# A change to a kernel

A Trainium2 kernel in Tile. Each change is traced through the code before it is run; then its result is given, and at the end why.

## The inputs

From the reference program:

~~~python
D_MODEL = 2048
BATCH = 1
SEQ = 256
DEPTH = 2
N_EVEN = (DEPTH + 1) // 2
N_ODD = DEPTH // 2
D_FF = 4096
GDN_HEADS = 8
GDN_DK = 128
GDN_DV = 128
GDN_QK_W = GDN_HEADS * GDN_DK
GDN_V_W = GDN_HEADS * GDN_DV
CONV_K = 4
CHUNK = 64
POOL_WINDOWS = (2, 4, 8, 16)
POOL_GROUPS = 4
POOL_W = D_MODEL // 2
POOL_GROUP_W = POOL_W // POOL_GROUPS
EVEN_IN = 2 * GDN_QK_W + 2 * GDN_V_W + 2 * GDN_HEADS + POOL_W
EVEN_MIX = GDN_V_W + POOL_W
MLA_HEADS = 16
Q_LORA = 512
KV_LORA = 512
NOPE = 128
ROPE = 64
V_HEAD = 128
QK_HEAD = NOPE + ROPE
ODD_IN = Q_LORA + KV_LORA + ROPE
ROPE_THETA = 10000.0
Q_BLOCK = 128
EPS = 1e-6
kernel_name = 'hybrid_gdn_pool_mla_macaron'
~~~

The reference program's inputs, by name, type and shape:

~~~text
x: float32 [1, 256, 2048]
positions: int32 [1, 256]
ffn1_norm: float32 [2, 2048]
ffn1_w_gate: float32 [2, 2048, 4096]
ffn1_w_up: float32 [2, 2048, 4096]
ffn1_w_down: float32 [2, 4096, 2048]
mix_norm: float32 [2, 2048]
ffn2_norm: float32 [2, 2048]
ffn2_w_gate: float32 [2, 2048, 4096]
ffn2_w_up: float32 [2, 2048, 4096]
ffn2_w_down: float32 [2, 4096, 2048]
hyb_w_in: float32 [1, 2048, 5136]
gdn_conv: float32 [1, 4, 3072]
gdn_a_log: float32 [1, 8]
gdn_dt_bias: float32 [1, 8]
gdn_out_norm: float32 [1, 128]
pool_w: float32 [1, 4, 256, 256]
pool_scale: float32 [1, 1024]
hyb_w_out: float32 [1, 2048, 2048]
mla_w_in: float32 [1, 2048, 1088]
mla_q_norm: float32 [1, 512]
mla_kv_norm: float32 [1, 512]
mla_w_q_up: float32 [1, 512, 3072]
mla_w_kv_up: float32 [1, 512, 4096]
mla_q_head_norm: float32 [1, 192]
mla_k_head_norm: float32 [1, 192]
mla_w_out: float32 [1, 2048, 2048]
~~~

## The kernel

This version passes the check below.

~~~python
from contextlib import ExitStack
import numpy as np
import concourse.bass as bass
import concourse.tile as tile
from concourse import bass_utils, mybir
from concourse._compat import with_exitstack
F32 = mybir.dt.float32
F32R = mybir.dt.float32r
BF16 = mybir.dt.bfloat16
I32 = mybir.dt.int32
AF = mybir.ActivationFunctionType
ALU = mybir.AluOpType
AX = mybir.AxisListType
PSUM = bass.MemoryType.PSUM
P = 128
S = 256
D = 2048
KT = 16
DFF = 4096
NF = 32
EPS = 1e-6
EXTRA = 64
APART = 528
SINGLE = (16, 0)
VALUES = (48, 48)
GH = 8
MH = 16
NEG = -1e30
TWO_PI = 6.283185307179586
C1 = 6.28125
C2 = float(np.float32(1.93500518798828125e-3))
C3 = TWO_PI - C1 - C2
MAGIC = 12582912.0
PI_LO = 3.1415925
CG = ["sgt", "tri", "m16", "m32", "m64", "bd16", "e16", "neg"]
GDN_BANKS = 4, 4
MLA_BANKS = 4, 4
LAG = 1500.0
POOL_ORDER = [6, 7, 4, 5, 2, 3, 0, 1]
LN_EXP = "natural_log_exp_and_others"
SILU = "silu_and_others"
class Chains:
    def __init__(self):
        self.clock = 0.0
        self.live = []
    def spawn(self, gen, after=(), delay=0.0):
        c = dict(gen=gen, wake=self.clock + delay, after=list(after), done=False)
        self.live.append(c)
        return c
    def poll(self):
        for c in list(self.live):
            if c["done"] or c["wake"] > self.clock or not all(a["done"] for a in c["after"]):
                continue
            try:
                r = next(c["gen"])
                if isinstance(r, (list, tuple)):
                    c["after"], c["wake"] = list(r), self.clock
                else:
                    c["after"], c["wake"] = [], self.clock + r
            except StopIteration:
                c["done"] = True
                self.live.remove(c)
    def wait(self, ready):
        while not ready():
            ws = [c["wake"] for c in self.live if all(a["done"] for a in c["after"])]
            self.clock = max(self.clock, min(ws))
            self.poll()
class LateList:
    def __init__(self, get, n):
        self.get, self.n = get, n
    def __len__(self):
        return self.n
    def __getitem__(self, k):
        return self.get(k)
class Builder:
    def __init__(self, ctx, tc, ins, out):
        self.ctx, self.tc, self.nc, self.i, self.out = ctx, tc, tc.nc, ins, out
        self.act_set = None
        self.last_table = None
        pool = lambda name, bufs, **kw: ctx.enter_context(tc.tile_pool(name=name, bufs=bufs, **kw))
        self.cst = pool("cst", 1)
        self.xp = pool("xp", 1)
        self.wp = pool("wp", 4)
        self.tp = pool("tp", 2)
        self.ps = pool("ps", 1, space=PSUM)
        self.n = 0
        self.recent = list(range(8))
        self.ch = Chains()
    def nm(self, s):
        self.n += 1
        return f"{s}_{self.n}"
    def behind(self, inst, earlier):
        dep = mybir.DependencyInfo(mybir.DependencyClass.NoSync, mybir.DependencyReason.DATA)
        self.tc.add_manual_dep(inst.ins, earlier.ins.name, dep, reason="issue order")
    def table(self, which, out, in_, func, **kw):
        nc = self.nc
        if which != self.act_set:
            ld = nc.scalar.preload_act_table_set(which)
            if self.last_table is not None:
                self.behind(ld, self.last_table)
            self.last_table = ld
            self.act_set = which
        a = nc.scalar.activation(out, in_, func, **kw)
        self.behind(a, self.last_table)
        self.last_table = a
        return a
    def banks(self, mm, aux):
        recent = self.recent
        self.bank = {"mm": sorted(range(mm), key=recent.index), "aux": sorted(range(8 - aux, 8), key=recent.index)}
    def psum(self, tag):
        q = self.bank[tag]
        q.append(q.pop(0))
        self.recent.remove(q[-1])
        self.recent.append(q[-1])
        return self.ps.tile([P, 512], F32, tag=f"bank{q[-1]}", name=self.nm(tag))
    def tmp(self, shape, tag, bufs=2, dtype=F32):
        return self.tp.tile(shape, dtype, tag=tag, bufs=bufs, name=self.nm(tag))
    def split_hi_lo(self, dst, src, scale=None):
        nc = self.nc
        if scale is None:
            nc.scalar.copy(dst[:, 0, :], src)
            nc.vector.tensor_tensor(dst[:, 1, :], src, dst[:, 0, :].bitcast(F32), op=ALU.subtract)
        else:
            nc.scalar.activation(dst[:, 0, :], src, AF.Copy, scale=scale)
            nc.vector.scalar_tensor_tensor(
                dst[:, 1, :], src, scale, dst[:, 0, :].bitcast(F32), op0=ALU.mult, op1=ALU.subtract
            )
    def raw_tile(self):
        return self.wp.tile([P, 2048], F32, tag="raw", bufs=3, name=self.nm("raw"))
    def weight_tiles(self):
        return [self.wp.tile([P, 1024 + EXTRA], F32R, tag=tag, bufs=4, name=self.nm(tag)) for tag in ("whi", "wlo")]
    def split(self, hi, lo, src):
        self.last_cast = self.nc.scalar.copy(hi, src)
        self.nc.vector.tensor_tensor(lo, src, hi.bitcast(F32), op=ALU.subtract)
    def piece(self, raw, h, side):
        hi, lo = (t[:, c : c + 1024] for t, c in zip(self.weight_tiles(), side))
        self.split(hi, lo, raw[:, h : h + 1024])
        return hi, lo
    def couple(self, t):
        return t[:, 0 : 2 * APART].rearrange("p (u c) -> p u c", u=2)[:, :, 0:512]
    def both(self, raw, h):
        hi, lo = (self.couple(t) for t in self.weight_tiles())
        self.split(hi, lo, raw[:, h : h + 1024].rearrange("p (u c) -> p u c", u=2))
        return [(hi[:, u, :], lo[:, u, :]) for u in (1, 0)]
    def paired_weights(self, slabs):
        for ap in slabs:
            for c in range(0, ap.shape[1], 2048):
                raw = self.raw_tile()
                self.nc.sync.dma_start(raw, ap[:, c : c + 2048])
                for h in (0, 1024):
                    yield self.both(raw, h)
    def mm(self, out, lhsT, rhs, start=True, stop=True):
        n = int(np.prod(rhs.shape[1:]))
        rate = 4 if rhs.dtype == F32 or (rhs.dtype == F32R and n < 256) else 1
        self.ch.clock += max(n * rate, 64) / 2.4
        return self.nc.tensor.matmul(out, lhsT, rhs, start=start, stop=stop)
    def step(self, ps, ws, act, first, last, turn=False):
        whole = act.rearrange("p a t -> p (a t)")
        def high():
            for o, (hi, lo) in zip(ps, ws):
                self.last_mm = self.mm(o, hi, whole, start=first, stop=last and turn)
        def low():
            for o, (hi, lo) in list(zip(ps, ws))[::-1]:
                self.last_mm = self.mm(o[:, 0:S], lo, act[:, 0, :], start=False, stop=last and not turn)
        for f in ((low, high) if turn else (high, low)):
            f()
    def pair(self, stream, acts, turn=False):
        K = len(acts)
        ps = [self.psum("mm") for _ in range(2)]
        for k in range(K):
            if k % 4 == 0:
                pieces = next(stream)
            c = slice(k % 4 * P, k % 4 * P + P)
            self.ch.wait(lambda: acts[k] is not None)
            last = k == K - 1
            self.step(ps, [(hi[:, c], lo[:, c]) for hi, lo in pieces], acts[k], k == 0, last, turn and last)
            self.ch.poll()
        return ps
    def lone(self, slab, acts):
        raw = self.raw_tile()
        self.nc.sync.dma_start(raw, slab)
        ps = self.psum("mm")
        for k in range(KT):
            if k % 8 == 0:
                hi, lo = self.piece(raw, 128 * k, SINGLE)
            c = slice(k % 8 * P, k % 8 * P + P)
            self.step([ps], [(hi[:, c], lo[:, c])], acts[k], k == 0, k == KT - 1)
            self.ch.poll()
        return ps
    def joined(self, out, ps, R):
        self.nc.scalar.copy(out, ps[:, S : 2 * S])
        self.nc.vector.tensor_tensor(out, ps[:, 0:S], out, op=ALU.add)
        self.nc.vector.tensor_tensor(out, out, R, op=ALU.mult)
    def mm3(self, ps, wh, wl, act, first, last):
        self.mm(ps[:, 0:256], wh, act[:, 0, :], start=first, stop=False)
        self.mm(ps[:, 0:256], wh, act[:, 1, :], start=False, stop=False)
        self.mm(ps[:, 0:256], wl, act[:, 0, :], start=False, stop=last)
    def squares(self, dst, src):
        nc = self.nc
        sq = self.tmp([P, dst.shape[2]], f"sqf{dst.shape[2]}", 2)
        nc.scalar.square(sq, src)
        nc.scalar.square(dst[:, 0, :], src)
        nc.gpsimd.tensor_tensor(dst[:, 1, :], sq, dst[:, 0, :].bitcast(F32), op=ALU.subtract)
    def total(self, out, which, sq):
        self.mm(out, which, sq[:, 0, :], start=True, stop=False)
        self.mm(out, which, sq[:, 1, :], start=False, stop=True)
    def rsqrt(self, out, ss, scale, newton, tag="rs"):
        nc = self.nc
        shp = [out.shape[0], int(np.prod(out.shape[1:]))]
        eps = self.eps[: shp[0], :]
        if not newton:
            self.table(LN_EXP, out, ss, AF.Ln, scale=scale, bias=eps)
            self.table(LN_EXP, out, out, AF.Exp, scale=-0.5)
            return
        ln = self.tmp(shp, tag + "l", 1)
        self.table(LN_EXP, ln, ss, AF.Ln, scale=scale, bias=eps)
        r = self.tmp(shp, tag + "r", 1)
        m = self.tmp(shp, tag + "m", 1)
        self.table(LN_EXP, r, ln, AF.Exp, scale=-0.5)
        nc.vector.tensor_scalar(m, ss, scale, EPS, op0=ALU.mult, op1=ALU.add)
        nc.vector.tensor_tensor(m, m, r, op=ALU.mult)
        nc.vector.tensor_tensor(m, m, r, op=ALU.mult)
        nc.vector.tensor_scalar(m, m, -0.5, 1.5, op0=ALU.mult, op1=ALU.add)
        nc.vector.tensor_tensor(out, r, m, op=ALU.mult)
    def token_major(self, r, out):
        ps = self.psum("aux")
        for t in range(2):
            self.nc.tensor.matmul(ps[:, t : t + 1], r[:, t * P : t * P + P], self.ident[:, 0:1], start=True, stop=True)
        self.nc.vector.tensor_copy(out, ps[:, 0:2])
        return out
    def constants(self, gain):
        nc = self.nc
        self.ca = self.cst.tile([P, 2, P], F32, name="ca")
        self.gains = self.cst.tile([P, 6, KT], F32, name="gains")
        self.eps = self.cst.tile([P, 1], F32, name="eps")
        self.ident, self.ones = self.ca[:, 0, :], self.ca[:, 1, :]
        self.ones_r = self.cst.tile([P, P], F32R, name="ones_r")
        nc.vector.memset(self.eps, EPS)
        nc.scalar.dma_start(self.gains, self.i["gains"])
        self.warm_up()
        self.begin_norm(gain)
        self.x = []
    def warm_up(self):
        z = self.tmp([P, S], "sq")
        self.nc.vector.memset(z, 0.0)
        self.banks(7, 1)
        ps = self.psum("aux")
        for n in range(8):
            self.nc.tensor.matmul(ps[:, 0:S], z[:, 0:P], z, start=n == 0, stop=n == 7)
    def load_rest(self):
        self.nc.sync.dma_start(self.ca, self.i["ca"])
        last = self.last_cast
        self.behind(self.nc.scalar.copy(self.ones_r, self.ones), last)
        for d in range(KT):
            self.feed_squares(d, d < 6, last)
    def begin_norm(self, gain):
        self.gain = gain
        self.xg = [None] * KT
        self.acc = self.tmp([P, S], "acc", 1)
    def feed_parts(self, d):
        t = self.xp.tile([P, 2, S], F32R, tag=f"xg{d}", name=self.nm("xg"))
        self.split_hi_lo(t, self.x[d], self.gains[:, self.gain, d : d + 1])
        self.xg[d] = t
    def feed_squares(self, d, pool, earlier=None):
        nc = self.nc
        eng = nc.gpsimd if pool else nc.vector
        dst = self.acc if d == 0 else self.tmp([P, S], "sq")
        if pool:
            eng.tensor_tensor(dst, self.x[d], self.x[d], op=ALU.mult)
        else:
            a = nc.scalar.square(dst, self.x[d])
            if earlier is not None:
                self.behind(a, earlier)
        if d > 0:
            eng.tensor_tensor(self.acc, self.acc, dst, op=ALU.add)
    def feed_norm(self, d):
        self.feed_parts(d)
        self.feed_squares(d, d < KT - 2)
    def end_norm(self, after):
        ps = self.psum("aux")
        m = self.nc.tensor.matmul(ps[:, :S], self.ones, self.acc, start=True, stop=True)
        self.behind(m, after)
        R = self.tp.tile([P, S], F32, tag="R", bufs=1, name=self.nm("R"))
        self.rsqrt(R, ps[:, :S], 1.0 / D, True)
        return R
    def add_residual(self, d, ps, half):
        x = self.x[d]
        for c in (slice(S, 2 * S), slice(0, S)):
            if half:
                self.nc.vector.scalar_tensor_tensor(x, ps[:, c], 0.5, x, op0=ALU.mult, op1=ALU.add)
            else:
                self.nc.vector.tensor_tensor(x, ps[:, c], x, op=ALU.add)
    def project(self, slabs, acts, half, after):
        st = self.paired_weights([slabs[d] for d in range(KT // 2)])
        for d in range(0, KT, 2):
            for e, ps in enumerate(self.pair(st, acts)):
                self.add_residual(d + e, ps, half)
                after(d + e)
    def ffn(self, wgu, wd, after, start=False):
        nc, tc = self.nc, self.tc
        with tc.tile_pool(name=self.nm("gp"), bufs=1) as gp:
            self.banks(6, 2)
            xg = self.xg
            def opening():
                ps = [[self.psum("mm") for _ in range(2)] for _ in range(2)]
                for c in range(4):
                    x = self.xp.tile([P, 4, S], F32, tag=f"x{c}", name=f"x{c}")
                    self.x += [x[:, k, :] for k in range(4)]
                    raw = self.raw_tile()
                    tiles = [self.weight_tiles() for _ in range(2)]
                    n = 2 if c == 0 else 4
                    for k0 in range(0, 4, n):
                        nc.sync.dma_start(x[:, k0 : k0 + n, :], self.i["x"][:, 4 * c + k0 : 4 * c + k0 + n, :])
                        cols = slice(P * k0, P * (k0 + n))
                        quad = lambda t: t.rearrange("p (u c) -> p u c", u=2)[:, :, cols]
                        for f in range(2):
                            nc.sync.dma_start(quad(raw[:, 1024 * f : 1024 * f + 1024]), quad(wgu[f][:, 1024 * c : 1024 * c + 1024]))
                        for m in range(k0, k0 + n):
                            self.feed_parts(4 * c + m)
                        ws = []
                        for f in range(2):
                            hi, lo = (self.couple(t)[:, :, cols] for t in tiles[f])
                            self.split(hi, lo, quad(raw[:, 1024 * f : 1024 * f + 1024]))
                            ws.append([(hi[:, u, :], lo[:, u, :]) for u in (1, 0)])
                        for m in range(n):
                            d = 4 * c + k0 + m
                            w = slice(P * m, P * m + P)
                            for f in range(2):
                                last = d == KT - 1
                                self.step(ps[f], [(hi[:, w], lo[:, w]) for hi, lo in ws[f]], xg[d], d == 0, last, last and f == 1)
                self.load_rest()
                return ps
            def gated(pg, pu):
                t, u = (gp.tile([P, S], F32, tag=n, bufs=3, name=self.nm(n)) for n in ("t", "u"))
                self.joined(t, pg, R)
                self.table(SILU, t, t, AF.Silu)
                self.joined(u, pu, R)
                nc.vector.tensor_tensor(u, u, t, op=ALU.mult)
                gt = gp.tile([P, 2, S], F32R, name=self.nm("g"))
                self.split_hi_lo(gt, u)
                return gt
            early = opening() if start else []
            st = self.paired_weights([wgu[f] for f in range(len(early), NF)])
            g, R = [], None
            if early:
                R = self.end_norm(self.last_mm)
            for f in range(NF):
                ps = early.pop(0) if early else self.pair(st, xg, R is None)
                if R is None:
                    R = self.end_norm(self.last_mm)
                g.append(gated(*ps))
            self.project(wd, g, True, after)
    def store(self, d):
        self.nc.scalar.dma_start(self.out[:, d, :], self.x[d])
def gdn(b, after):
    nc, tc, i, ch, mm = b.nc, b.tc, b.i, b.ch, b.mm
    tt = nc.vector.tensor_tensor
    stt = nc.vector.scalar_tensor_tensor
    ts_ = nc.vector.tensor_scalar
    blk = [slice(0, P), slice(P, 2 * P)]
    flat = lambda t: t.rearrange("p a s -> p (a s)")
    with tc.tile_pool(name="ga", bufs=1) as ga, tc.tile_pool(name="gd", bufs=1) as gp:
        b.banks(*GDN_BANKS)
        grid = ["nx", "y"] + [f"h{k}" for k in range(4, 8)] + [f"U{k}" for k in range(4)]
        tl = lambda shape, tag, bufs=1, dtype=F32: (ga if tag in grid else gp).tile(
            shape, dtype, tag=tag, bufs=bufs, name=b.nm(tag))
        par = tl([P, 144], "par")
        nc.scalar.dma_start(par, i["gpar"])
        cw = par[:, 0:96].rearrange("p (c k) -> p c k", k=4)
        alog, dtb = par[:, 96:112], par[:, 112:128]
        onorm, pscale = par[:, 128:129], par[:, 129:137]
        raw = tl([P, KT, 16], "cb", 2)
        nc.scalar.dma_start(raw, i["wab"])
        wab = tl([P, KT, 2, 16], "h7", 1, F32R)
        nc.scalar.copy(wab[:, :, 0, :], raw)
        tt(wab[:, :, 1, :], raw, wab[:, :, 0, :].bitcast(F32), op=ALU.subtract)
        cg = tl([P, len(CG), P], "cg")
        nc.scalar.dma_start(cg, i["cg"])
        C = {n: cg[:, k, :] for k, n in enumerate(CG)}
        mask2 = tl([P, 2, P], "mask2", 1, BF16)
        for t in range(2):
            nc.scalar.copy(mask2[:, t, :], C["neg"])
        identb = tl([P, P], "identb", 1, BF16)
        nc.scalar.copy(identb, b.ident)
        xg = b.xg
        st = b.paired_weights([i["wgi"][u] for u in range(20)])
        R = None
        def units():
            nonlocal R
            ps = b.pair(st, xg, R is None)
            if R is None:
                R = b.end_norm(b.last_mm)
            return ps
        def conv(cts):
            cb = tl([P, 2, 260], "cb", 2)
            y = tl([P, 2, S], "y", 4)
            for u, (ct, ps) in enumerate(zip(cts, units())):
                nc.gpsimd.memset(cb[:, u, 0:3], 0.0)
                b.joined(cb[:, u, 3:259], ps, R)
                nc.scalar.activation(y[:, u, :], cb[:, u, 0:S], AF.Copy, scale=cw[:, ct, 0:1])
                for j in range(1, 4):
                    stt(y[:, u, :], cb[:, u, j : j + S], cw[:, ct, j : j + 1], y[:, u, :], op0=ALU.mult, op1=ALU.add)
            return y
        sm = lambda tag: tl([P, 2, 8], tag)
        ab, na, e1, u1, l1 = (tl([P, 2, 16], n) for n in ("ab", "na", "e1", "u1", "l1"))
        g, beta, nbeta, ea = (sm(n) for n in ("g", "beta", "nbeta", "ea"))
        eab = tl([P, 16], "eab")
        eAs, neB = tl([P, 8], "eAs"), tl([P, 8], "neB")
        eA = eab[:, 0:8]
        def gates():
            pab = b.psum("aux")
            for k in range(KT):
                mm(pab[0:32, :], flat(wab[:, k]), flat(xg[k]), start=k == 0, stop=k == KT - 1)
            sab = tl([32, 512], "dec", 2)
            nc.vector.tensor_copy(sab, pab[0:32, :])
            yield 2 * LAG
            Rt = b.token_major(R, tl([P, 2], "Rt"))
            ps = b.psum("aux")
            for t in range(2):
                c = slice(16 * t, 16 * t + 16)
                for a in range(2):
                    mm(ps[:, c], sab[:, S * a + P * t : S * a + P * t + P], C["e16"][0:32, 0:16], start=a == 0, stop=a == 1)
            for t in range(2):
                ts_(ab[:, t, :], ps[:, 16 * t : 16 * t + 16], Rt[:, t : t + 1], None, op0=ALU.mult)
            tt(ab[:, :, 0:8], ab[:, :, 0:8], dtb.rearrange("p (t h) -> p t h", t=2), op=ALU.add)
            ts_(na, ab, -1.0, None, op0=ALU.mult)
            tt(na, na, ab, op=ALU.min)
            b.table(LN_EXP, e1, na, AF.Exp)
            ts_(u1, e1, 1.0, None, op0=ALU.add)
            b.table(LN_EXP, l1, u1, AF.Ln)
            b.table(LN_EXP, ea, alog.rearrange("p (t h) -> p t h", t=2), AF.Exp)
            ts_(u1, u1, -1.0, None, op0=ALU.add)
            tt(u1, e1, u1, op=ALU.subtract)
            tt(l1, l1, u1, op=ALU.add)
            ts_(u1, ab, 0.0, None, op0=ALU.max)
            tt(u1, u1, l1, op=ALU.add)
            stt(g, u1[:, :, 0:8], -1.0, ea, op0=ALU.mult, op1=ALU.mult)
            ts_(na, ab, 0.0, None, op0=ALU.min)
            tt(na, na, l1, op=ALU.subtract)
            b.table(LN_EXP, beta, na[:, :, 8:16], AF.Exp)
            ts_(nbeta, beta, -1.0, None, op0=ALU.mult)
            yield 6 * LAG
            ps = b.psum("aux")
            mm(ps[:, 0:8], C["sgt"], g[:, 0, :])
            mm(ps[:, 8:16], C["tri"], g[:, 1, :])
            b.table(LN_EXP, eab, ps[:, 0:16], AF.Exp)
            ts_(eAs, eA, P ** -0.5, None, op0=ALU.mult)
            ts_(neB, eab[:, 8:16], -1.0, None, op0=ALU.mult)
        at, s21 = [None] * GH, [None] * GH
        nX = tl([P, 16, P], "nx")
        dec = [None] * GH
        def decay(h):
            tg = tl([P, 2, P], "tg", 2)
            for t in range(2):
                nc.scalar.activation(tg[:, t, :], C["tri"], AF.Copy, scale=g[:, t, h : h + 1])
            yield LAG
            ps = b.psum("aux")
            mm(ps[:, 0:S], C["sgt"], flat(tg), start=True, stop=False)
            mm(ps[:, 0:S], identb, flat(mask2), start=False, stop=True)
            mm(ps[:, S : S + P], b.ones, tg[:, 1, :])
            d = tl([P, 4, P], "dec", 2)[:, 0:3, :]
            b.table(LN_EXP, flat(d), ps[:, 0 : 3 * P], AF.Exp)
            dec[h] = d
        def keys(h, y):
            sqs = [tl([P, 2, S], "sq", 2, F32R), tl([P, 2, S], f"U{h % 4}", 1, F32R)]
            for u in range(2):
                b.squares(sqs[u], y[:, u, :])
            yield 3 * LAG
            ps = b.psum("aux")
            for u in range(2):
                b.total(ps[:, S * u : S * u + S], b.ones_r, sqs[u])
            rs = tl([P, 2, S], f"h{4 + h % 3}")
            b.rsqrt(flat(rs), ps, 1.0, False)
            tt(flat(y), flat(y), flat(rs), op=ALU.mult)
            dc = ch.spawn(decay(h), after=[gate_chain])
            yield [dc]
            yield 2 * LAG
            k, d = y[:, 1, :], dec[h]
            p0 = b.psum("aux")
            mm(p0, k[:, blk[0]], flat(y))
            p1 = b.psum("aux")
            mm(p1[:, 0:S].rearrange("p (a j) -> p a j", a=2), k[:, blk[1]], y[:, :, blk[1]])
            a = tl([P, 3, P], f"at{h}")
            hb = 2 * h
            stt(nX[:, hb, :], p0[:, 2 * P : 3 * P], nbeta[:, 0, h : h + 1], d[:, 0, :], op0=ALU.mult, op1=ALU.mult)
            stt(a[:, 0, :], p0[:, 0:P], P ** -0.5, d[:, 0, :], op0=ALU.mult, op1=ALU.mult)
            stt(a[:, 1, :], p0[:, P : 2 * P], eAs[:, h : h + 1], d[:, 2, :], op0=ALU.mult, op1=ALU.mult)
            s = tl([P, P], f"s21{h}")
            nc.scalar.activation(s, p0[:, 3 * P : 4 * P], AF.Copy, scale=eA[:, h : h + 1])
            stt(nX[:, hb + 1, :], p1[:, P : 2 * P], nbeta[:, 1, h : h + 1], d[:, 1, :], op0=ALU.mult, op1=ALU.mult)
            stt(a[:, 2, :], p1[:, 0:P], P ** -0.5, d[:, 1, :], op0=ALU.mult, op1=ALU.mult)
            at[h], s21[h] = a, s
        gate_chain = None
        key_chains = []
        for p in range(GH // 2):
            ys = []
            for h in (2 * p, 2 * p + 1):
                ch.wait(lambda: len(key_chains) < 4 or key_chains[h - 4]["done"])
                ys.append(conv((h, GH + h)))
                if gate_chain is None:
                    gate_chain = ch.spawn(gates())
            for y in ys:
                b.table(SILU, flat(y), flat(y), AF.Silu)
            ch.wait(lambda: all(c["done"] for c in key_chains))
            for y, h in zip(ys, (2 * p, 2 * p + 1)):
                key_chains.append(ch.spawn(keys(h, y), delay=3 * LAG))
        T, U = [None] * 4, [None] * 4
        sel = []
        def base():
            raw = b.raw_tile()
            nc.sync.dma_start(raw, flat(i["sel"]))
            for k in range(4):
                t = tl([P, 4, P], "y", 4, F32R)
                nc.scalar.copy(flat(t), raw[:, 512 * k : 512 * k + 512])
                sel.append(t)
            xd = tl([P, 16, 16], "cb", 2)
            for d in range(8):
                r = slice(16 * d, 16 * d + 16)
                nc.sync.dma_start(xd[r, :, :], nX[r, :, r])
            U16 = tl([P, 16, 16], "cb", 2)
            nc.vector.tensor_copy(U16, C["e16"][:, None, 0:16].to_broadcast([P, 16, 16]))
            xs = tl([P, 2, S], "dec", 2, F32R)
            b.split_hi_lo(xs, flat(xd))
            yield 8 * LAG
            for r in range(15):
                ps = b.psum("aux")
                b.total(ps[:, 0:256], sel[r // 4][:, r % 4, :], xs)
                xr = ps[:, 0:256].rearrange("p (a j) -> p a j", j=16)[:, :, r + 1 : 16]
                tm = tl([P, 16, 16], "tg", 2)
                tt(tm[:, :, r + 1 : 16], xr, U16[:, :, r : r + 1].to_broadcast([P, 16, 15 - r]), op=ALU.mult)
                tt(U16[:, :, r + 1 : 16], U16[:, :, r + 1 : 16], tm[:, :, r + 1 : 16], op=ALU.add)
                yield LAG
            for k in range(4):
                T[k] = tl([P, 4, P], f"h{4 + k}")
                U[k] = tl([P, 4, P], f"U{k}")
                for a in range(4):
                    tt(U[k][:, a, :].rearrange("p (d j) -> p d j", j=16),
                       U16[:, 4 * k + a : 4 * k + a + 1, :].to_broadcast([P, 8, 16]),
                       C["bd16"].rearrange("p (d j) -> p d j", j=16), op=ALU.mult)
                yield LAG
        def transposed(dst, src):
            ps = b.psum("aux")
            for a in range(4):
                nc.tensor.transpose(ps[:, a * P : a * P + P], src[:, a, :], b.ident)
                ch.clock += P / 2.4
            nc.scalar.copy(flat(dst), ps)
        def doubling(k):
            zz = tl([P, 4, P], "y", 4)
            yield LAG * (k + 1)
            transposed(T[k], U[k])
            for lvl in ("m16", "m32", "m64"):
                yield 2 * LAG
                ps = b.psum("aux")
                for a in range(4):
                    mm(ps[:, a * P : a * P + P], nX[:, 4 * k + a, :], T[k][:, a, :])
                tt(zz, ps.rearrange("p (a j) -> p a j", a=4), C[lvl][:, None, :].to_broadcast([P, 4, P]), op=ALU.mult)
                yield 2 * LAG
                ps = b.psum("aux")
                for a in range(4):
                    mm(ps[:, a * P : a * P + P], zz[:, a, :], U[k][:, a, :])
                tt(flat(U[k]), ps, flat(U[k]), op=ALU.add)
                if lvl != "m64":
                    yield 2 * LAG
                    transposed(T[k], U[k])
        bc = ch.spawn(base(), after=key_chains)
        doubles = [ch.spawn(doubling(k), after=[bc]) for k in range(4)]
        z = []
        for h in range(0, GH, 2):
            for e, ps in enumerate(units()):
                t = tl([P, 272], f"z{h + e}")[:, 0:S]
                b.joined(t, ps, R)
                z.append(t)
        for h in range(GH):
            b.table(SILU, z[h], z[h], AF.Silu)
        o = [None] * GH
        def head(h, v):
            pt = b.psum("aux")
            for t in range(2):
                nc.tensor.transpose(pt[:, t * P : t * P + P], v[:, blk[t]], b.ident)
                ch.clock += P / 2.4
            vb = tl([P, 2, P], "vb", 2)
            nc.scalar.copy(flat(vb), pt[:, 0:S])
            yield LAG
            hb = 2 * h
            u_ = [U[hb // 4][:, hb % 4 + t, :] for t in range(2)]
            uu = tl([P, 3, P], "uu", 2)
            ps = b.psum("aux")
            mm(ps[:, 0:P], u_[0], vb[:, 0, :])
            nc.scalar.activation(uu[:, 0, :], ps[:, 0:P], AF.Copy, scale=beta[:, 0, h : h + 1])
            yield LAG
            ps = b.psum("aux")
            mm(ps[:, 0:P], s21[h], uu[:, 0, :])
            stt(uu[:, 2, :], ps[:, 0:P], neB[:, h : h + 1], vb[:, 1, :], op0=ALU.mult, op1=ALU.add)
            yield LAG
            ps = b.psum("aux")
            mm(ps[:, 0:P], u_[1], uu[:, 2, :])
            nc.scalar.activation(uu[:, 1, :], ps[:, 0:P], AF.Copy, scale=beta[:, 1, h : h + 1])
            yield LAG
            po = b.psum("aux")
            mm(po[:, 0:S], uu[:, 0, :], flat(at[h][:, 0:2, :]), start=True, stop=False)
            mm(po[:, P:S], uu[:, 1, :], at[h][:, 2, :], start=False, stop=True)
            sq = tl([P, 2, S], "osq", 2, F32R)
            b.squares(sq, po[:, 0:S])
            og = tl([P, S], "og", 2)
            tt(og, po[:, 0:S], z[h], op=ALU.mult)
            yield LAG
            pq = b.psum("aux")
            b.total(pq[:, 0:S], b.ones_r, sq)
            rs = tl([P, S], "dif", 2)
            b.rsqrt(rs, pq[:, 0:S], 1.0 / P, False)
            stt(og, og, onorm, rs, op0=ALU.mult, op1=ALU.mult)
            t = oa[:, h] if h < 4 else tl([P, 2, S], f"h{h}", 1, F32R)
            b.split_hi_lo(t, og)
            o[h] = t
        ch.wait(lambda: all(c["done"] for c in doubles))
        oa = tl([P, 4, 2, S], "nx", 1, F32R)
        heads = []
        for p in range(GH // 2):
            y = conv((2 * GH + 2 * p, 2 * GH + 2 * p + 1))
            b.table(SILU, flat(y), flat(y), AF.Silu)
            for e in range(2):
                prev = heads[-2:-1]
                heads.append(ch.spawn(head(2 * p + e, y[:, e, :]), after=prev, delay=4 * LAG))
        cnt = tl([P, 4, 16], "cnt")
        nc.scalar.dma_start(cnt, i["cnt"])
        nu = 0
        def wpool():
            raw = b.raw_tile()
            nc.sync.dma_start(raw, i["wpool"])
            for h in (0, 1024):
                yield b.piece(raw, h, SINGLE)
        pw = wpool()
        pt = [None] * GH
        def pooled(gi, df, whi, wlo):
            for n in range(2):
                ps = b.psum("aux")
                for k in range(2):
                    c = ((3 - gi) % 2 * 4 + n * 2 + k) * P
                    b.mm3(ps, whi[:, c : c + P], wlo[:, c : c + P], df[k], k == 0, k == 1)
                c = 2 * gi + n
                t = tl([P, 2, S], "y", 4, F32R) if c < 4 else tl([P, 2, S], f"U{(c - 4) ^ 2}", 1, F32R)
                b.split_hi_lo(t, ps[:, 0:S], pscale[:, c : c + 1])
                pt[POOL_ORDER.index(c)] = t
            yield 0
        pools = []
        for gi in (3, 2, 1, 0):
            df = []
            for n, ps in enumerate(units()):
                ch.wait(lambda: heads[n]["done"] and (len(pools) < 2 or pools[-2]["done"]))
                u = tl([P, 272], f"z{nu % 2}")
                nu += 1
                nc.gpsimd.memset(u[:, 0:16], 0.0)
                b.joined(u[:, 16:272], ps, R)
                cur, w = u, 1
                while w < 2 << gi:
                    nx = tl([P, 520], "cb", 2)[:, 0:272]
                    c0 = 2 * w - 1
                    tt(nx[:, c0:272], cur[:, c0:272], cur[:, c0 - w : 272 - w], op=ALU.add)
                    cur, w = nx, 2 * w
                dif = tl([P, S], "dif", 2)
                stt(dif, cur[:, 16:272], 1.0 / w, u[:, 16:272], op0=ALU.mult, op1=ALU.subtract)
                tt(dif[:, 0:16], cur[:, 16:32], cnt[:, gi, :], op=ALU.mult)
                tt(dif[:, 0:16], dif[:, 0:16], u[:, 16:32], op=ALU.subtract)
                dt = tl([P, 2, S], "sq" if n else "dec", 2, F32R)
                b.split_hi_lo(dt, dif)
                df.append(dt)
            if gi in (3, 1):
                whi, wlo = next(pw)
            ch.wait(lambda: all(c["done"] for c in (heads if gi < 3 else heads[0:4])))
            pools.append(ch.spawn(pooled(gi, df, whi, wlo), delay=5 * LAG))
        acts = LateList(lambda k: o[k] if k < GH else pt[k - GH], 2 * GH)
        b.project(i["wgo"], acts, False, after)
def mla(b, after):
    nc, tc, i, ch, mm = b.nc, b.tc, b.i, b.ch, b.mm
    tt = nc.vector.tensor_tensor
    stt = nc.vector.scalar_tensor_tensor
    ts_ = nc.vector.tensor_scalar
    blk = [slice(0, P), slice(P, 2 * P)]
    flat = lambda t: t.rearrange("p a s -> p (a s)")
    scale = 192 ** -0.5
    with tc.tile_pool(name="ma", bufs=1) as ga, tc.tile_pool(name="ml", bufs=1) as gp:
        b.banks(*MLA_BANKS)
        grid = [f"o{k}" for k in range(MH)] + [f"{t}{k}" for t in ("kv", "q") for k in range(4)]
        tl = lambda shape, tag, bufs=1, dtype=F32: (ga if tag in grid else gp).tile(
            shape, dtype, tag=tag, bufs=bufs, name=b.nm(tag))
        turn = {}
        def slot(name, first, count):
            k = turn[name] = (turn.get(name, -1) + 1) % count
            return b.xp.tile([P, 2, S], F32, tag=f"xg{first + k}", name=b.nm(name))
        T_, SQ, RS = ("t", 8), ("sq", 6), ("rs", 7)
        par = tl([P, 16], "par")
        nc.scalar.dma_start(par, i["mpar"])
        qg, kvg = par[:, 0:4], par[:, 4:8]
        qhn, qhp, khn, khp, inv = (par[:, c : c + 1] for c in range(8, 13))
        cm = tl([P, 2, P], "cm")
        nc.scalar.dma_start(cm, i["cm"][:, 0:2, :])
        swap = cm[:, 1, :]
        bd64 = tl([P, P], "bd64", 1, F32R)
        nc.scalar.copy(bd64, cm[:, 0, :])
        mf = tl([P, S], *T_)
        nc.scalar.dma_start(mf[:, 0:P], i["cm"][:, 2, :])
        maskq = tl([P, P], "maskq", 1, BF16)
        nc.scalar.copy(maskq, mf[:, 0:P])
        identb = tl([P, P], "identb", 1, BF16)
        nc.scalar.copy(identb, b.ident)
        xg = b.xg
        st = b.paired_weights([i["wmi"][u] for u in range(4)])
        R = None
        cos = sin = None
        def units():
            nonlocal R
            pss = b.pair(st, xg, R is None)
            if R is None:
                R = b.end_norm(b.last_mm)
            return [scaled(ps, R) for ps in pss]
        def scaled(ps, r):
            t = tl([P, S], *T_)
            b.joined(t, ps, r)
            return t
        def rotary():
            nonlocal cos, sin
            pos = tl([P, S], *T_, I32)
            nc.scalar.dma_start(pos, i["pos"])
            ang = tl([P, S], *RS)
            nc.vector.tensor_copy(ang, pos)
            ts_(ang, ang, inv, None, op0=ALU.mult)
            trig = []
            for off in (0.25, 0.0):
                k = tl([P, S], *RS)
                r = tl([P, S], f"trig{len(trig)}")
                ts_(k, ang, 1.0 / TWO_PI, off, op0=ALU.mult, op1=ALU.add)
                ts_(k, k, MAGIC, None, op0=ALU.add)
                ts_(k, k, MAGIC, None, op0=ALU.subtract)
                stt(r, k, -C1, ang, op0=ALU.mult, op1=ALU.add)
                stt(r, k, -C2, r, op0=ALU.mult, op1=ALU.add)
                stt(r, k, -C3, r, op0=ALU.mult, op1=ALU.add)
                ts_(r, r, off * TWO_PI, PI_LO, op0=ALU.add, op1=ALU.min)
                ts_(r, r, -PI_LO, None, op0=ALU.max)
                trig.append(r)
            for r in trig:
                b.table(SILU, r, r, AF.Sin)
            cos, sin = trig
        lat = {}
        sums = {}
        def latent(tag, n, t, gain):
            sq = tl([P, 2, S], *SQ, F32R)
            b.squares(sq, t)
            o = tl([P, 2, S], f"{tag}{n}", 1, F32R)
            b.split_hi_lo(o, t, gain[:, n : n + 1])
            lat.setdefault(tag, []).append(o)
            yield 4 * LAG
            if n == 0:
                sums[tag] = b.psum("aux")
            for a in range(2):
                mm(sums[tag][:, 0:S], b.ones_r, sq[:, a, :], start=n == 0 and a == 0, stop=n == 3 and a == 1)
            if n == 3:
                r = tl([P, S], f"r{tag}")
                b.rsqrt(r, sums[tag][:, 0:S], 1.0 / 512, True)
                if tag == "kv":
                    yield 6 * LAG
                    lat["kvt"] = b.token_major(r, tl([P, 2], "rt"))
                lat["r" + tag] = r
        def head_norm(t, width, gain, out, rope=None):
            sq = tl([P, 2, S], *SQ, F32R)
            b.squares(sq, t)
            yield 3 * LAG
            ps = b.psum("aux")
            b.total(ps[:, 0:S], b.ones_r if width == P else bd64, sq)
            rs = tl([P, S], *RS)
            b.rsqrt(rs, ps[:, 0:S], 1.0 / width, False)
            if rope is None:
                stt(out, t, gain, rs, op0=ALU.mult, op1=ALU.mult)
                yield 3 * LAG
                return
            stt(t, t, gain, rs, op0=ALU.mult, op1=ALU.mult)
            yield 3 * LAG
            ps = b.psum("aux")
            mm(ps[:, 0:S], swap, t)
            w = tl([P, S], *RS)
            tt(out, t, cos, op=ALU.mult)
            tt(w, ps[:, 0:S], sin, op=ALU.mult)
            tt(out, out, w, op=ALU.add)
            yield 2 * LAG
        for tag, gain in (("kv", kvg), ("q", qg)):
            for n in (0, 2):
                for e, t in enumerate(units()):
                    ch.spawn(latent(tag, n + e, t, gain), delay=LAG)
                if tag == "kv" and n == 0:
                    rotary()
        kp = tl([P, S], "kp")
        kpc = ch.spawn(head_norm(scaled(b.lone(i["wmk"], xg), R), 64, khp, kp, True), delay=LAG)
        o = [None] * MH
        def chunks():
            for g in range(4):
                for c, kinds in ((0, "kv"), (2048, "qr"), (4096, "kv"), (6144, "q")):
                    raw = b.raw_tile()
                    n = 1024 * len(kinds)
                    nc.sync.dma_start(raw[:, 0:n], i["wup"][g][:, c : c + n])
                    for h, kind in enumerate(kinds):
                        yield b.piece(raw, 1024 * h, VALUES) if kind == "v" else b.both(raw, 1024 * h)
        cks = chunks()
        def project(tag):
            ws = next(cks)
            pss = [b.psum("mm") for _ in range(2)]
            for k in range(4):
                c = slice(k * P, k * P + P)
                b.step(pss, [(hi[:, c], lo[:, c]) for hi, lo in ws], lat[tag][k], k == 0, k == 3)
                ch.poll()
            ch.wait(lambda: "r" + tag in lat)
            return [scaled(ps, lat["r" + tag]) for ps in pss]
        def attend(n, q, k, pe, v):
            e = n % 2
            pr = slice(64 * e, 64 * e + 64)
            ps = b.psum("aux")
            mm(ps[:, 0:P], q[:, blk[0]], k[:, blk[0]], start=True, stop=False)
            mm(ps[:, 0:P], pe[pr, blk[0]], kp[pr, blk[0]], start=False, stop=False)
            mm(ps[:, 0:P], identb, maskq, start=False, stop=True)
            mm(ps[:, P : 3 * P], q[:, blk[1]], k, start=True, stop=False)
            mm(ps[:, P : 3 * P], pe[pr, blk[1]], kp[pr, :], start=False, stop=False)
            mm(ps[:, 2 * P : 3 * P], identb, maskq, start=False, stop=True)
            mx = tl([P, 2], "mx", 4)
            nc.vector.tensor_reduce(mx[:, 0:1], ps[:, 0:P], axis=AX.X, op=ALU.max)
            nc.vector.tensor_reduce(mx[:, 1:2], ps[:, P : 3 * P], axis=AX.X, op=ALU.max)
            ts_(mx, mx, -scale, None, op0=ALU.mult)
            pp = slot("pp", 9, 4).rearrange("p a (c j) -> p (a c) j", j=P)
            sm = tl([P, 2], "sm", 4)
            b.table(LN_EXP, pp[:, 0, :], ps[:, 0:P], AF.Exp, scale=scale, bias=mx[:, 0:1], accum_out=sm[:, 0:1])
            b.table(LN_EXP, flat(pp[:, 1:3, :]), ps[:, P : 3 * P], AF.Exp, scale=scale,
                    bias=mx[:, 1:2], accum_out=sm[:, 1:2])
            nc.vector.reciprocal(sm, sm)
            ts_(pp[:, 0, :], pp[:, 0, :], sm[:, 0:1], None, op0=ALU.mult)
            ts_(pp[:, 1:3, :], pp[:, 1:3, :], sm[:, 1:2], None, op0=ALU.mult)
            yield 5 * LAG
            pt = b.psum("aux")
            for a in range(3):
                nc.tensor.transpose(pt[:, a * P : a * P + P], pp[:, a, :], b.ident)
                ch.clock += P / 2.4
            px = slot("px", 13, 3).rearrange("p a (c j) -> p (a c) j", j=P)
            nc.scalar.copy(flat(px[:, 0:3, :]), pt[:, 0:384])
            yield 1.5 * LAG
            po = b.psum("aux")
            c = slice(P * e, P * e + P)
            mm(po[:, 0:S], v[:, 0, c], flat(px[:, 0:2, :]), start=True, stop=False)
            mm(po[:, P:S], v[:, 1, c], px[:, 2, :], start=False, stop=True)
            t = tl([P, 2, S], f"o{n}", 1, F32R)
            b.split_hi_lo(t, po[:, 0:S])
            o[n] = t
        heads = []
        norms = []
        for p in range(MH // 2):
            if p >= 3:
                ch.wait(lambda: heads[2 * p - 5]["done"])
            cs = [kpc]
            kn = slot("kn", 0, 3)
            for e, t in enumerate(project("kv")):
                cs.append(ch.spawn(head_norm(t, P, khn, kn[:, e, :]), after=norms[-4:-3], delay=LAG))
                norms.append(cs[-1])
            pv = b.psum("mm")
            hi, lo = next(cks)
            for a in range(2):
                for k in range(4):
                    x, c, w = lat["kv"][k], slice(S * a, S * a + S), slice(S * k, S * k + S)
                    mm(pv[:, c], x[:, 0, blk[a]], hi[:, w], start=k == 0, stop=False)
                    mm(pv[:, c], x[:, 0, blk[a]], lo[:, w], start=False, stop=False)
                    mm(pv[:, c], x[:, 1, blk[a]], hi[:, w], start=False, stop=k == 3)
                    ch.poll()
            v = slot("v", 3, 3)
            ch.wait(lambda: "kvt" in lat)
            for a in range(2):
                nc.scalar.activation(v[:, a, :], pv[:, S * a : S * a + S], AF.Copy, scale=lat["kvt"][:, a : a + 1])
            qn = slot("qn", 6, 3)
            for e, t in enumerate(project("q")):
                cs.append(ch.spawn(head_norm(t, P, qhn, qn[:, e, :]), after=norms[-4:-3], delay=LAG))
                norms.append(cs[-1])
            if p % 2 == 0:
                rots = project("q")
            qp = tl([P, S], "qp", 3)
            cs.append(ch.spawn(head_norm(rots[p % 2], 64, qhp, qp, True), after=norms[-4:-3], delay=LAG))
            norms.append(cs[-1])
            for e in range(2):
                heads.append(ch.spawn(attend(2 * p + e, qn[:, e, :], kn[:, e, :], qp, v), after=cs + heads[-3:-2]))
        acts = LateList(lambda k: o[k], MH)
        b.project(i["wmo"], acts, False, after)
def layers(b):
    i = b.i
    b.constants(0)
    for l in range(2):
        def after_norm(n):
            def f(d):
                if d == 0:
                    b.begin_norm(n)
                b.feed_norm(d)
            return f
        b.ffn(i["w1gu"][l], i["w1d"][l], after_norm(3 * l + 1), l == 0)
        (gdn if l == 0 else mla)(b, after_norm(3 * l + 2))
        b.ffn(i["w2gu"][l], i["w2d"][l], after_norm(3) if l == 0 else b.store)
@with_exitstack
def program(ctx, tc, ins, out):
    layers(Builder(ctx, tc, ins, out))
def slabs(w):
    K, N = w.shape
    return w.reshape(K // P, P, N // P, P).transpose(2, 1, 0, 3).reshape(N // P, P, K)
def couples(u):
    n, _, K = u.shape
    return u.reshape(n // 2, 2, P, K // 512, 512)[:, ::-1].transpose(0, 2, 3, 1, 4).reshape(n // 2, P, 2 * K)
def columns(v, n):
    return v.reshape(n, P).T
def constants():
    p, j = np.arange(P)[:, None], np.arange(P)[None, :]
    f = lambda m: m.astype(np.float32)
    lvl = lambda s: f((p // (2 * s) == j // (2 * s)) & ((p // s) % 2 == 1) & ((j // s) % 2 == 0))
    neg = lambda m: np.where(m, np.float32(NEG), np.float32(0))
    ca = np.stack([f(p == j), np.ones((P, P), np.float32)], 1)
    cg = np.stack([f(p > j), f(p <= j), lvl(16), lvl(32), lvl(64), f(p // 16 == j // 16), f(p % 16 == j),
                   neg(j < p)], 1)
    sel = np.stack([f(p == 16 * (j // 16) + r) for r in range(16)], 1)
    t = np.arange(16)
    cnt = np.stack([1.0 / np.minimum(t + 1, 2 << k) for k in range(4)]).astype(np.float32)
    cnt = np.broadcast_to(cnt[None], (P, 4, 16))
    swap = f((p % 64 >= 32) & (j == p - 32)) * -1 + f((p % 64 < 32) & (j == p + 32))
    cm = np.stack([f(p // 64 == j // 64), swap, neg(j > p)], 1)
    inv = (10000.0 ** (-np.arange(0, 64, 2) / 64)).astype(np.float32)
    return ca, cg, sel, cnt, cm, inv
def prepare(a):
    n = {}
    ca, cg, sel, cnt, cm, inv = constants()
    n.update(ca=ca, cg=cg, sel=sel, cnt=cnt, cm=cm)
    n["x"] = a["x"][0].reshape(S, KT, P).transpose(2, 1, 0)
    g = [columns(a[k][l], KT) for l in range(2) for k in ("ffn1_norm", "mix_norm", "ffn2_norm")]
    n["gains"] = np.stack(g, 1)
    for f in ("1", "2"):
        gate, up = ([slabs(a[f"ffn{f}_w_{k}"][l]) for l in range(2)] for k in ("gate", "up"))
        both = [np.stack([g, u], 1).reshape(2 * NF, P, D) for g, u in zip(gate, up)]
        n[f"w{f}gu"] = np.stack([couples(w) for w in both])
        n[f"w{f}d"] = np.stack([couples(slabs(a[f"ffn{f}_w_down"][l])) for l in range(2)])
    w = a["hyb_w_in"][0]
    u = slabs(np.concatenate([w[:, :4096], w[:, 4112:]], 1))
    qk = np.stack([u[8 * c + h] for h in range(GH) for c in range(2)])
    n["wgi"] = couples(np.concatenate([qk, u[24:32], u[16:24], u[32:40][[6, 7, 4, 5, 2, 3, 0, 1]]], 0))
    n["wab"] = w[:, 4096:4112].reshape(KT, P, 16).transpose(1, 0, 2)
    gpar = np.zeros((P, 144), np.float32)
    gpar[:, 0:96] = a["gdn_conv"][0].reshape(4, 24, P).transpose(2, 1, 0).reshape(P, 96)
    gpar[:, 96:112] = np.tile(a["gdn_a_log"][0], 2)[None]
    gpar[:, 112:128] = np.tile(a["gdn_dt_bias"][0], 2)[None]
    gpar[:, 128] = a["gdn_out_norm"][0]
    gpar[:, 129:137] = columns(a["pool_scale"][0], 8)
    n["gpar"] = gpar
    pw = a["pool_w"][0].reshape(4, 2, P, 2, P)[::-1]
    n["wpool"] = pw.transpose(2, 0, 3, 1, 4).reshape(P, 2048)
    w = a["hyb_w_out"][0]
    n["wgo"] = couples(slabs(np.concatenate([w[:1024]] + [w[1024 + P * c : 1152 + P * c] for c in POOL_ORDER], 0)))
    w = a["mla_w_in"][0]
    u = slabs(np.concatenate([w[:, 512:1024], w[:, :512], w[:, 1024:1088], w[:, 1024:1088]], 1))
    n["wmi"], n["wmk"] = couples(u[:8]), u[8]
    wq = a["mla_w_q_up"][0].reshape(4, P, MH, 192)
    wk = a["mla_w_kv_up"][0].reshape(4, P, MH, 256)
    per = lambda m: m.transpose(1, 0, 2).reshape(P, -1)
    up = []
    for h in range(0, MH, 4):
        for p in (h, h + 2):
            up += [per(wk[:, :, p + e, :P]) for e in (1, 0)]
            up += [per(wk[:, :, p : p + 2, P:].reshape(4, P, S))]
            up += [per(wq[:, :, p + e, :P]) for e in (1, 0)]
            if p == h:
                up += [per(wq[:, :, q : q + 2, P:].reshape(4, P, P)) for q in (h + 2, h)]
    n["wup"] = np.concatenate(up, 1).reshape(P, 4, -1).transpose(1, 0, 2)
    n["wmo"] = couples(slabs(a["mla_w_out"][0]))
    n["pos"] = np.broadcast_to(a["positions"].reshape(1, S), (P, S))
    mpar = np.zeros((P, 16), np.float32)
    mpar[:, 0:4] = columns(a["mla_q_norm"][0], 4)
    mpar[:, 4:8] = columns(a["mla_kv_norm"][0], 4)
    for c, k in ((8, "mla_q_head_norm"), (10, "mla_k_head_norm")):
        mpar[:, c] = a[k][0][:P]
        mpar[:, c + 1] = np.tile(a[k][0][P:], 2)
    mpar[:, 12] = np.tile(inv, 4)
    n["mpar"] = mpar
    return {k: np.ascontiguousarray(v) for k, v in n.items()}
def kernel(**inputs):
    import concourse.bacc as bacc
    from concourse.bass_utils import run_bass_kernel_spmd
    arrays = prepare({k: np.asarray(v) for k, v in inputs.items()})
    nc = bacc.Bacc("TRN2", target_bir_lowering=False, num_devices=1)
    ins = {k: nc.dram_tensor(f"in_{k}", v.shape, mybir.dt.from_np(v.dtype), kind="ExternalInput").ap()
           for k, v in arrays.items()}
    out = nc.dram_tensor("out", (P, KT, S), F32, kind="ExternalOutput").ap()
    with tile.TileContext(nc) as tc:
        program(tc, ins, out)
    r = run_bass_kernel_spmd(nc, [{f"in_{k}": v for k, v in arrays.items()}], core_ids=[0])
    y = r.results[0]["out"]
    return np.ascontiguousarray(y.transpose(2, 1, 0).reshape(1, S, D))
~~~

## The check

Each version is built for the chip and then run in the instruction-level simulator with its race detector on. The run must end, and the outputs must be finite and agree with the reference within bounds. A version can fail by a data race, a semaphore race, a deadlock, NaN or inf, wrong values, a read of memory that it has not written, or a refusal by the build. The simulator fills memory that was never written with NaN and refuses most reads of bytes that still belong to an earlier tile. Tile gives a tile its slot at its first write; tiles of one tag take their slots in the order in which the code first writes them, while other ready work may be reordered; a deadlock over slots is found when the kernel is built.

## Change 1, to the kernel above

~~~diff
--- before.py
+++ after.py
@@ -164,7 +164,7 @@
                 self.last_mm = self.mm(o[:, 0:S], lo, act[:, 0, :], start=False, stop=last and not turn)
         for f in ((low, high) if turn else (high, low)):
             f()
-    def pair(self, stream, acts, turn=False):
+    def pair(self, stream, acts, turn=None, then=None):
         K = len(acts)
         ps = [self.psum("mm") for _ in range(2)]
         for k in range(K):
@@ -173,7 +173,9 @@
             c = slice(k % 4 * P, k % 4 * P + P)
             self.ch.wait(lambda: acts[k] is not None)
             last = k == K - 1
-            self.step(ps, [(hi[:, c], lo[:, c]) for hi, lo in pieces], acts[k], k == 0, last, turn and last)
+            self.step(ps, [(hi[:, c], lo[:, c]) for hi, lo in pieces], acts[k], k == 0, last, k == turn)
+            if k == turn and then is not None:
+                then()
             self.ch.poll()
         return ps
     def lone(self, slab, acts):
@@ -252,7 +254,7 @@
         last = self.last_cast
         self.behind(self.nc.scalar.copy(self.ones_r, self.ones), last)
         for d in range(KT):
-            self.feed_squares(d, d < 6, last)
+            self.feed_squares(d, False, last)
     def begin_norm(self, gain):
         self.gain = gain
         self.xg = [None] * KT
@@ -327,7 +329,7 @@
                             w = slice(P * m, P * m + P)
                             for f in range(2):
                                 last = d == KT - 1
-                                self.step(ps[f], [(hi[:, w], lo[:, w]) for hi, lo in ws[f]], xg[d], d == 0, last, last and f == 1)
+                                self.step(ps[f], [(hi[:, w], lo[:, w]) for hi, lo in ws[f]], xg[d], d == 0, last)
                 self.load_rest()
                 return ps
             def gated(pg, pu):
@@ -342,13 +344,16 @@
             early = opening() if start else []
             st = self.paired_weights([wgu[f] for f in range(len(early), NF)])
             g, R = [], None
-            if early:
-                R = self.end_norm(self.last_mm)
+            pss = early
             for f in range(NF):
-                ps = early.pop(0) if early else self.pair(st, xg, R is None)
-                if R is None:
-                    R = self.end_norm(self.last_mm)
-                g.append(gated(*ps))
+                if f >= len(pss):
+                    def then():
+                        nonlocal R
+                        R = self.end_norm(self.last_mm)
+                    turn = None if R else KT // 2 - 1 if early else KT - 1
+                    pss = pss + [self.pair(st, xg, turn, then)]
+                for ps in pss[len(g) :] if R else []:
+                    g.append(gated(*ps))
             self.project(wd, g, True, after)
     def store(self, d):
         self.nc.scalar.dma_start(self.out[:, d, :], self.x[d])
@@ -387,7 +392,7 @@
         R = None
         def units():
             nonlocal R
-            ps = b.pair(st, xg, R is None)
+            ps = b.pair(st, xg, KT - 1 if R is None else None)
             if R is None:
                 R = b.end_norm(b.last_mm)
             return ps
~~~

### Trace

1. The diff, hunk by hunk.
 - `pair` signature: `turn=False` becomes `turn=None, then=None`. `turn` was a flag and is now an index.
 - `pair` body: `self.step(..., last, k == turn)`, then `if k == turn and then is not None: then()`. This touches the order of `low` and `high` on the two "mm" banks.
 - `load_rest`: the squares of all 16 tiles go to ScalarE and the adds to VectorE. Tags "sq" (2 slots) and "acc" (1 slot), `[P, S]`.
 - `opening`: the last `step` loses its turn. Four "mm" banks.
 - `ffn` loop: `pss`, the closure `then`, and `gated` called in a batch. Six "mm" banks, one "aux" bank, tags "R", "t", "u".
 - `gdn.units`: passes `KT - 1 if R is None else None`.

2. `load_rest`. Does every `acc` byte get written before it is read? For d=0, `dst = self.acc` is written by `nc.scalar.square`. For d=1..15, a "sq" tile is written by ScalarE and then read by `eng.tensor_tensor(self.acc, self.acc, dst, op=ALU.add)` on VectorE. The edge `self.behind(a, earlier)` points back to the last cast of the opening, also on ScalarE and earlier in the code. At two slots, square d=3 waits for the add of d=1, which depends on nothing later. `x[0..15]` are all loaded in `opening`. This closes.

3. `opening` without a turn. At d=15, `high` issues with stop False, then `low` issues `stop=last and not turn` = True on columns 0:256. Every ordinary pair ends with these same instructions. The group began with a full-width `start=True` at d=0, so all 512 columns hold sums. Bits and data are right.

4. The first `ffn`, banks. `warm_up` leaves `recent` = 0..7. `banks(6, 2)` gives mm [0..5] and aux [6, 7]. `opening` takes 0, 1, 2, 3.
 - f=0 and f=1: `f >= len(pss)` is false (length 2), R is None, and the inner list is empty.
 - f=2: `early` still has 2 entries, so turn = 16//2 - 1 = 7. The pair takes banks 4 and 5. At k=7 `low` goes first with start False, onto columns already opened at k=0, then `high` with start False. `then()` takes bank 6 for the norm and sets R.
 - The rest of the pair ends at k=15. Then `pss[0:]` gives three calls of `gated`, and `g` has length 3.
 - f=3: the pair takes banks 0 and 1, whose readers in `gated` are already in the code.
 Does the norm matmul in the middle disturb an open group? The Trainium skill's PSUM page says that `first_mm` clears a whole bank over the quadrants written, and only that bank. Bank 6 is neither 4 nor 5. This closes.

5. Counts and waits. `st` is built from `range(2, 32)`, 30 slabs, and f=2..31 consumes 30. At f=31 `pss` reaches 32 and `g` reaches 32. "t" and "u" have 3 slots, and their readers come in the same `gated`. The norm needs `acc`, which ScalarE and VectorE compute behind the last cast of the opening. Weight pieces for k=8..15 need slots released by matmuls earlier on TensorE. No cycle appears. `nonlocal R` binds to `g, R = [], None`. `if R` tests a tile object where the old code tested `is None`; nothing printed gives a tile a false value.

6. The later `ffn` calls. `early` is [], so at f=0 the turn is 15 and `then()` runs after the last step. At k=15, `low` goes first and `high` carries stop over all 512 columns, as before. At f=1, R is set and turn is None; `k == None` is never true. `gdn.units` gives 15, then None, which is also the old order. `project` gives None.

7. Remaining callers of `pair`. `mla.units` is not in the diff and still reads `pss = b.pair(st, xg, R is None)`. What does a boolean do under `k == turn`?
 - First call: `R is None` is True. In Python `1 == True`, so the turn falls at k=1. Both groups are already open there, and `then` is None. R comes from the `end_norm` that follows. Harmless.
 - Calls 2, 3 and 4 (kv n=2, q n=0, q n=2): the argument is False. `0 == False` is true, so the turn falls at k=0, where `first` is also True.

8. That step by hand. `for f in ((low, high) if turn else (high, low))` runs `low` first: `self.mm(o[:, 0:S], lo, act[:, 0, :], start=False, ...)` for both banks. These are the first accesses to freshly taken "mm" tiles. Then `high` issues `self.mm(o, hi, whole, start=first, ...)` with start True over 512 columns.
 In mla the mm list has four banks. Call 1 takes two, call 2 the other two, which earlier phases used; call 3 reuses those of call 1.

9. What does the first `low` do? The PSUM page of the Trainium skill states that a matmul without `first_mm` accumulates where the bit is set and overwrites where it is clear, and that bits stay set until a `first_mm` matmul covers the bank and quadrant. The banks of call 2 were last written by groups of `gdn` or the first-layer `ffn` phases, and mm groups span columns 0:512 on all 128 partitions. So the bits of columns 0:256 are set. The new tile's first instruction adds to bytes that the earlier tile left. It is a read-modify-write on data that the new tile never wrote. The check refuses a read of an earlier tile's bytes, and its simulator follows the written-bits.

10. If that access were let through, what remains? `high` with start True clears the bits and overwrites, so stale values do not survive. The product lo × act_hi of k=0 is lost in three of the four latent pairs. k=1..15 are complete. The loss is one sixteenth of the small correction terms: finite and slight. Whether it exceeds the bounds cannot be formed from the printed lines.

11. Could ordering rescue the k=0 `low`? TensorE matmuls start and complete in program order per the skill, and both write the same tile, so `low` stays ahead of `high`. Nothing in `psum` clears a bank. `b.lone` and mla's inner `project` call `step` with turn left False, so they remain right.

12. Weighing. The changed `ffn` and `gdn` paths hold; their riskiest access, the norm in the middle of a pair, is closed by its separate bank 6. The untouched `mla.units` passes False, which matches k=0, on every schedule. Its first effect is an accumulate onto another tile's PSUM bytes; its second is a lost correction term. The forecast is a refused read of an earlier tile's data, with slight wrong values or a pass as the alternatives if the accumulate is not counted as a read.

Verdict before the run: it reads memory that it has not written, or goes out of bounds (chance of passing: 24 in 100).

### Result

The version read memory that it had not written, or went out of bounds.

~~~text
RuntimeError: Attempt to read data for psum tensor mm_2936_18482 (id: 449) accessed memory that's potentially conflicting with
  - mm_2879_18141 (line 115, id: 444)
~~~

## Trying a fix

Steps 7 to 9 found it: `mla.units` still passes a boolean. The refused tile is mm_2936_18482 (id 449); the bytes belong to the earlier mm_2879_18141 (line 115, id 444). The repair must pass an index or `None` at this one remaining caller.

~~~diff
--- before.py
+++ after.py
@@ -715,5 +715,5 @@
         def units():
             nonlocal R
-            pss = b.pair(st, xg, R is None)
+            pss = b.pair(st, xg, KT - 1 if R is None else None)
             if R is None:
                 R = b.end_norm(b.last_mm)
~~~

The first mla pair now turns at k=15, and the next three never turn, so each bank opens with the full-width `high` and start True, as in the passing kernel. No slot or bank count changes. What remains is a fault hidden later in the run, or in the new mid-pair norm of the first `ffn`; the trace closed that one, and the failing tile suggests that it was passed. A pass is very likely. Chance of passing: 94 in 100.

The patched version passed the check.

The run confirms that `mla.units` was the last caller to mend; the patched version was not run on a chip. The patch cures the fault: `high` with start True opens every "mm" group in these pairs again. It adds no wait and gives up no part of the change, since the index form, `then` and the norm in the middle of the first `ffn`'s third pair all stay. The other printed callers of `pair` needed no edit.

## Why change 1 failed

The deciding rule has two parts. From Python: `k == turn` compares an index, and `0 == False`. From the PSUM page: a matmul without `first_mm` accumulates where the bit is set, so a `low` that leads at k=0 reads the old tile's bytes. The first version protected this with `turn and last`, which kept `low` from leading at k=0.

On a chip the page's rules say `high` with start True then clears and overwrites, so stale sums vanish, but k=0's lo product is lost in three calls. That is a real error; its size against the bounds was not run.

The trace in hindsight. The forecast was right. Step 7 decided it, by following the caller that the change left alone; steps 8 and 9 carried it to the accumulating matmul on a fresh tile. One sentence of step 9 is false: the banks of call 2 were last written not by `gdn` or a first-layer `ffn` but by the last `project` pair of layer 1's first `ffn` (l = 1), since `layers` runs that `ffn` before `mla` and its last pair took the two most recent of the "mm" banks. Those groups also span columns 0:512, so the step's conclusion stands. Rechecked: four `units` calls, three with False; `range(2, 32)` gives 30 slabs; banks 4 and 5 for the pair at f=2, bank 6 for the norm. Step 5's remark on the truth value of R rested on unprinted builder behaviour; the patched version keeps `if R` and passes, which bears it out. The results settle that the checker refuses the k=0 `low`, as step 12 expected, and that the patched version passes with the norm in the middle of a pair. They leave open step 10's question of how much the lost term matters.

To carry over. When a boolean parameter becomes an index compared with `==`, check every caller left unedited: False matches 0 and True matches 1. For a PSUM group like those of `pair`, check that the first matmul into each fresh tile still has `start=True`.
